# A change to a kernel

A Trainium2 kernel in raw Bass. Each change is traced through the code before it is run; then its result is given, and at the end why.

## The inputs

From the reference program:

~~~python
D_MODEL = 1024
BATCH = 1
SEQ = 512
DEPTH = 1
CHUNK = 64
N_META = 16
EPS = 1e-6
D_MIX = D_MODEL
M_HEADS = 4
M_HEAD_DIM = (D_MIX // 2) // M_HEADS
M_WIDTH = M_HEADS * M_HEAD_DIM
CONV_W = 4
F_HEADS = 8
F_HEAD_DIM = (D_MIX - M_WIDTH) // F_HEADS
F_WIDTH = F_HEADS * F_HEAD_DIM
Q_BLOCK = 128
PROJ_SIZES = (M_WIDTH, M_WIDTH, M_WIDTH, M_WIDTH, M_HEADS, M_HEADS, F_WIDTH, F_WIDTH, F_WIDTH, F_HEADS)
PROJ_DIM = 4 * M_WIDTH + 2 * M_HEADS + 3 * F_WIDTH + F_HEADS
PEER_HEADS = 8
N_KEYS = 128
N_EXPERTS = N_KEYS * N_KEYS
PEER_TOPK = 16
PEER_QDIM = 256
PEER_HALF = PEER_QDIM // 2
PEER_TOKEN_BLOCK = 128
D_FF = 2816
FOURIER_GROUPS = 8
FOURIER_GROUP_DIM = 64
D_FOURIER = FOURIER_GROUPS * FOURIER_GROUP_DIM
D_SCONV = 512
SCONV_WIDTH = 3
DN_HEADS = 4
DN_HEAD_DIM = 128
D_DN = DN_HEADS * DN_HEAD_DIM
DN_CONV_WIDTH = 3
N_BRANCH = 3
PROJ_SIZES_2 = (D_FOURIER, 3 * D_SCONV, 3 * D_DN, D_DN, 2 * DN_HEADS, 2 * DN_HEADS, N_BRANCH * D_MODEL)
def setup_inputs(seed=0):
    out = dict(first_inputs(seed))
    for name, value in second_inputs(seed + 1).items():
        if name != "x":
            out[name + "_2"] = value
    return out
def setup_inputs(seed=0):
    import zlib
    import numpy as np
    out = dict(_drawn_inputs(seed))
    spreads = {}
    factors = {'b_igate': 8.0,
     'm_out_norm': 4.64,
     'f_q_norm': 8.0,
     'f_k_norm': 8.0,
     'norm_ffn': 5.503,
     'dn_norm_2': 4.165}
    for name, (base, spread) in spreads.items():
        noise = np.random.default_rng([zlib.crc32(name.encode()), seed]).standard_normal(out[name].shape)
        drawn = base * np.exp(spread * noise) if base else spread * noise
        out[name] = __import__('jax').numpy.asarray(drawn.astype(out[name].dtype))
    for name, factor in factors.items():
        out[name] = (out[name] * factor).astype(out[name].dtype)
    return out
~~~

## The kernel

This version passes the check below. Parts that the changes do not touch are left out, as marked.

~~~python
from contextlib import ExitStack
import numpy as np
import concourse.bass as bass
from concourse import mybir
ALU = mybir.AluOpType
ACT = mybir.ActivationFunctionType
AX = mybir.AxisListType
F32 = mybir.dt.float32
F32R = mybir.dt.float32r
U32 = mybir.dt.uint32
P = 128
D = 1024
META = 16
T = 512
# ... lines 15 to 19 left out
TB = [(b * P, min(P, L - b * P)) for b in range((L + P - 1) // P)]
MH, FH, FD = 4, 8, 64
# ... lines 22 to 31 left out
WIDE = 512
# ... lines 33 to 85 left out
class Steps:
    def __init__(self, sem, names, looped=False):
        self.sem, self.names, self.looped = sem, list(names), looped
        self.index = {n: i for i, n in enumerate(self.names)}
        assert len(self.index) == len(self.names)
    def at(self, eng, name, turn=0):
        v = turn * len(self.names) + (self.index[name] + (1 if self.looped else 0))
        if not isinstance(v, int) or v > 0:
            eng.wait_ge(self.sem, v)
    def done(self, ins):
        ins.then_inc(self.sem, 1)
# ... lines 97 to 100 left out
    cols = w.shape[2]
# ... lines 102 to 111 left out
    cols = w.shape[2]
# ... lines 113 to 116 left out
class Splitter:
    def __init__(self, nc, e, name, parts=2, hi=None, lo=None):
        self.nc, self.e, self.base, self.parts = nc, e, e.base[name], parts
        self.cols = e.w[name].shape[2]
        self.h, self.l = hi, lo
    def hi(self, act, it, k, dst=None, free=None):
        e = self.e
        act.wait_ge(e.slot_full[k % SLOTS], it * 16 + 16 * ((self.base + k) // SLOTS + 1))
        act.wait_ge(e.tiles_used, it * SLOTS + (self.base + k + 5 - self.parts))
        self.nc.scalar.activation(self.h[:, k % self.parts, 0:self.cols], e.ring[:, k % SLOTS, 0:self.cols],
                                  ACT.Copy).then_inc(e.hi_done, 1)
    def lo(self, dve, it, k):
        e = self.e
        dve.wait_ge(e.hi_done, it * SLOTS + (self.base + k + 1))
# ... lines 131 to 133 left out
    def wait(self, pe, it, k):
        pe.wait_ge(self.e.lo_done, it * SLOTS + (self.base + k + 1))
# ... lines 136 to 154 left out
def phase_linear(nc, e, name, nxt, src, n, evac, parts):
# ... lines 156 to 159 left out
    def store(eng, it, k):
        eng.wait_ge(e.tiles_used, it * SLOTS + (wt.base + k + 5))
        evac[1](it, k, e.ps[:, 2 * k:2 * k + 2, 0:HL]).then_inc(taken, 1)
# ... lines 163 to 192 left out
def phase_norm(nc, e, tag, src, gain, dst, tail=None):
    by_act, by_dve, sum_done = e.sem(f"{tag}_by_act"), e.sem(f"{tag}_by_dve"), e.sem(f"{tag}_sum")
# ... lines 195 to 198 left out
    with nc.Block() as block:
        @block.scalar
        def _(act):
            for c in range(0, DC, 2):
                if c >= 4:
                    act.wait_ge(sum_done, c - 3)
                nc.scalar.activation(e.sq[:, c % 4], src[:, c], ACT.Square).then_inc(by_act, 1)
            act.wait_ge(sum_done, DC)
            nc.scalar.activation(halves(e.r0), e.ps[:, 0:2, 0:HL], ACT.Sqrt, bias=e.eps[:, 0:1],
                                 scale=1.0 / D).then_inc(by_act, 1)
            if tail is None:
                for c in range(DC):
                    act.wait_ge(by_dve, first + c + 1)
                    nc.scalar.activation(dst[0][:, c], tmp[:, c % 4], ACT.Copy).then_inc(by_act, 1)
        @block.tensor
        def _(pe):
            for c in range(DC):
                pe.wait_ge(by_dve if c % 2 else by_act, c // 2 + 1)
# ... lines 217 to 221 left out
        def _(dve):
            for c in range(1, DC, 2):
                if c >= 4:
                    dve.wait_ge(sum_done, c - 3)
                nc.vector.tensor_tensor(e.sq[:, c % 4], src[:, c], src[:, c], ALU.mult).then_inc(by_dve, 1)
            dve.wait_ge(by_act, first)
            nc.vector.reciprocal(e.r1, e.r0).then_inc(by_dve, 1)
            dve.wait_ge(by_dve, first)
            for c in range(DC):
                if tail is None and c >= 4:
                    dve.wait_ge(spent, c - 3)
                nc.vector.scalar_tensor_tensor(out=tmp[:, c % 4], in0=src[:, c], scalar=gain[:, c:c + 1], in1=e.r1,
                                               op0=ALU.mult, op1=ALU.mult).then_inc(by_dve, 1)
                if tail is not None:
                    dve.wait_ge(by_dve, first + c + 1)
# ... lines 237 to 239 left out
        def _(pool):
            if tail is None:
                for c in range(DC):
                    pool.wait_ge(by_act, first + c + 1)
                    nc.gpsimd.tensor_tensor(dst[1][:, c], tmp[:, c % 4], dst[0][:, c].bitcast(F32),
                                            ALU.subtract).then_inc(spent, 1)
def phase_split(nc, e, tag, src, dst):
    rounded = e.sem(f"{tag}_hi")
    with nc.Block() as block:
        @block.scalar
        def _(act):
            for i in range(len(src)):
                nc.scalar.activation(dst[0][:, i], src[i], ACT.Copy).then_inc(rounded, 1)
# ... lines 253 to 262 left out
def phase_head_norm(nc, e, tag, tiles, per, scale, gains, outs=None, mul=None):
# ... lines 264 to 267 left out
    rows = 16
    at = slice(SPREAD_AT, SPREAD_AT + rows)
    pick, spread = (e.c[f"{x}_pair" if per == 2 else f"{x}_all"] for x in ("pick", "spread"))
    with nc.Block() as block:
        @block.scalar
        def _(act):
# ... lines 274 to 278 left out
            nc.scalar.activation(halves(e.r0[at]), e.ps[at, 0:2, 0:HL], ACT.Sqrt, bias=e.eps[at, 0:1],
                                 scale=scale).then_inc(squares, 1)
# ... lines 281 to 298 left out
        def _(dve):
            dve.wait_ge(squares, n + 1)
            nc.vector.reciprocal(e.r1[at], e.r0[at]).then_inc(scaled, 1)
            for i in range(n):
                dve.wait_ge(sums, n + i + 1)
                r = e.ps[:, 2 + 2 * (i % 3):4 + 2 * (i % 3), 0:HL]
                for o, g in zip(outs[i] if outs else [tiles[i]], gains[i]):
                    ap = nc.vector.scalar_tensor_tensor(out=halves(o), in0=halves(tiles[i]), scalar=g, in1=r,
                                                        op0=ALU.mult, op1=ALU.mult)
                ap.then_inc(scaled, 1)
                if mul is not None and i % 2:
                    dve.wait_ge(scaled, i + 2)
                    nc.vector.tensor_tensor(tiles[i], tiles[i], mul[i], ALU.mult)
        @block.gpsimd
        def _(pool):
            for i in range(0, n if mul is not None else 0, 2):
                pool.wait_ge(scaled, i + 2)
                nc.gpsimd.tensor_tensor(tiles[i], tiles[i], mul[i], ALU.mult).then_inc(gated, 1)
def phase_conv_silu(nc, e, tag, tiles, taps):
    k = len(taps[0])
    st = [Steps(e.sem(f"{tag}{b}"), [f"tap{j}" for j in range(k)] + ["silu"]) for b in range(2)]
    with nc.Block() as block:
        @block.vector
        def _(dve):
            for i in range(len(tiles)):
                x, out, s = tiles[i], e.sq[:, i % 2], st[i % 2]
                for j, (d, w) in enumerate(taps[i]):
                    s.at(dve, f"tap{j}", i // 2)
                    if d == 0:
                        nc.vector.tensor_scalar(out, x, w, None, ALU.mult).then_inc(s.sem, 1)
                    else:
                        o = out[:, -d:L] if d < 0 else out[:, 0:L - d]
                        xi = x[:, 0:L + d] if d < 0 else x[:, d:L]
                        nc.vector.scalar_tensor_tensor(out=o, in0=xi, scalar=w, in1=o, op0=ALU.mult,
# ... lines 333 to 339 left out
def phase_values(nc, e, nxt, src, vt, parts):
    name = "w_v"
    out, taken = e.sem("v_out"), e.sem("v_taken")
    nb = len(TB)
    wt = Splitter(nc, e, name, 4, *parts)
    flat = src.flat
    with nc.Block() as block:
# ... lines 347 to 350 left out
        def _(pe):
            for it in range(2):
                wt.wait(pe, it, SLOTS - 1)
                for b, (t0, rows) in enumerate(TB):
# ... lines 355 to 365 left out
        def _(act):
            for k in range(SLOTS):
                wt.hi(act, 0, k)
            for it in range(2):
                for b, (t0, rows) in enumerate(TB):
                    if b < nb - 1:
                        act.wait_ge(out, it * (nb - 1) + b + 1)
                    else:
                        act.wait_ge(e.tiles_used, e.base[name] + SLOTS * (it + 1) + 4)
                    nc.scalar.activation(vt[0:rows, b, it * WIDE:(it + 1) * WIDE], e.ps[0:rows, b, :],
                                         ACT.Copy).then_inc(taken, 1)
# ... lines 377 to 391 left out
def phase_gates1(nc, e, src, g, raw, parts):
    st = Steps(e.sem("g1"), ["hi", "lo", "z", "bias", "abs", "exp", "ln", "min", "lf", "cum", "a", "runmax", "at", "evac"])
    with nc.Block() as block:
# ... lines 395 to 398 left out
        def _(pe):
# ... lines 400 to 408 left out
            for b, (t0, rows) in enumerate(TB):
# ... lines 410 to 415 left out
        def _(act):
            act.wait_ge(e.sems["wg1_in"], 16)
            nc.scalar.activation(parts[0], raw, ACT.Copy).then_inc(st.sem, 1)
            st.at(act, "bias")
            nc.scalar.activation(halves(g.raw), e.ps[0:16, 0:2, 0:HL], ACT.Identity,
                                 bias=e.p["bias1"][0:16]).then_inc(st.sem, 1)
            st.at(act, "abs")
            nc.scalar.activation(g.t1, g.raw, ACT.Abs).then_inc(st.sem, 1)
            st.at(act, "exp")
            nc.scalar.activation(g.t2, g.t1, ACT.Exp, scale=-1.0).then_inc(st.sem, 1)
            st.at(act, "ln")
            nc.scalar.activation(g.t1, g.t2, ACT.Ln, bias=e.one[0:16]).then_inc(st.sem, 1)
        @block.vector
        def _(dve):
# ... lines 430 to 436 left out
            nc.vector.tensor_tensor_scan(g.cum, e.ones_row[0:16], g.t2, 0.0, ALU.mult, ALU.add).then_inc(st.sem, 1)
# ... lines 438 to 443 left out
            st.at(dve, "evac")
            nc.vector.tensor_copy(g.acol[:, 0:4], e.ps[:, 4, 0:16].rearrange("p (b h) -> p b h", h=4))
            nc.vector.tensor_copy(g.acol[0:16, 4], e.ps[0:16, 4, 16:20]).then_inc(st.sem, 1)
def pieces(t0):
    return [(a, b) for a, b in ((t0, WIDE), (WIDE, L)) if a < b]
def counts(order):
    return {step: i + 1 for i, step in enumerate(order)}
def phase_mlstm(nc, e, g, q, k, vt, y):
    nb = len(TB)
    heads = range(MH)
    by_pe, by_act, by_dve = e.sem("ml_pe"), e.sem("ml_act"), e.sem("ml_dve")
    fills = [(h, x) for h in heads for x in ["nm"] + list(range(nb)) + ["guard"]]
    pe_order = []
    for u, (h, x) in enumerate(fills):
        pe_order.append(("fill", h, x))
        if x == "guard" and h == MH - 1:
            pe_order.append(("sum", h, nb - 1))
        elif x == "nm" and h:
            pe_order.append(("sum", h - 1, nb - 1))
        elif x in range(1, nb):
            pe_order.append(("sum", h, x - 1))
    act_order, dve_order = [("nm", 0)], [("diag", 0)]
    for h in heads:
        more = h + 1 < MH
        act_order += [("exp", h, sb) for sb in range(nb)] + [("guard", h)] + [("nm", h + 1)] * more + [("abs", h)]
        dve_order += ([("weigh", h, sb) for sb in range(nb)] + [("diag", h + 1)] * more +
                      [("max", h), ("recip", h), ("out", h)])
    pe_at, act_at, dve_at = counts(pe_order), counts(act_order), counts(dve_order)
    et, pt, nm = e.sq[:, 0:2], e.sq[:, 2:4], e.et
    num, den = 2048, 3072
    psf, c = e.psf, e.c
    slot = {f: 1024 * (u % 2) for u, f in enumerate(fills)}
    with nc.Block() as block:
        @block.tensor
        def _(pe):
            def fill(h, x):
                u, at = fills.index((h, x)), slot[h, x]
                if u >= 2:
                    h0, x0 = fills[u - 2]
                    if x0 in ("nm", "guard"):
                        pe.wait_ge(by_act, act_at[x0, h0])
                    else:
                        pe.wait_ge(by_dve, dve_at["weigh", h0, x0])
                if x == "nm":
                    for a, b in pieces(0):
                        mm = nc.tensor.matmul(psf[:, at + a:at + b], c["bc_nm"][0:4, h * P:(h + 1) * P],
                                              g.rmax[:, a:b])
                elif x == "guard":
                    for a, b in pieces(0):
                        nc.tensor.matmul(psf[:, at + a:at + b], c["bc_nm"][0:4, h * P:(h + 1) * P], g.rmax[:, a:b],
                                         start=True, stop=False)
                        mm = nc.tensor.matmul(psf[:, at + a:at + b], c["bc_nf"][0:16, h * P:(h + 1) * P],
                                              g.cum[:, a:b], start=False, stop=True)
                else:
                    t0, rows = TB[x]
                    for a, b in pieces(t0):
                        mm = nc.tensor.matmul(psf[0:rows, at + a:at + b], k[:, h, t0:t0 + rows], q[:, h, a:b])
                mm.then_inc(by_pe, 1)
            def add(h, sb):
                t0, rows = TB[sb]
                pe.wait_ge(by_dve, dve_at["weigh", h, sb])
                if sb == 0 and h:
                    pe.wait_ge(by_dve, dve_at["out", h - 1])
                last = sb == nb - 1
                for a, b in pieces(t0):
                    end = last if b == L else sb == nb - 2
                    nc.tensor.matmul(psf[:, num + a:num + b], vt[0:rows, sb, h * P:(h + 1) * P],
                                     pt[0:rows, sb % 2, a:b], start=(sb == 0), stop=end)
                    mm = nc.tensor.matmul(psf[:, den + a:den + b], c["ones"][0:rows], pt[0:rows, sb % 2, a:b],
                                          start=(sb == 0), stop=end)
                mm.then_inc(by_pe, 1)
            for what, h, x in pe_order:
                if what == "fill":
# ... lines 517 to 520 left out
        def _(act):
            def maxima(h):
                act.wait_ge(by_pe, pe_at["fill", h, "nm"])
                if h:
                    act.wait_ge(by_dve, dve_at["diag", h - 1])
                at = slot[h, "nm"]
                nc.scalar.activation(nm, psf[:, at:at + L], ACT.Copy).then_inc(by_act, 1)
            maxima(0)
            for h in heads:
                for sb, (t0, rows) in enumerate(TB):
                    act.wait_ge(by_dve, dve_at["weigh", h, sb - 2] if sb >= 2 else dve_at["diag", h])
                    if h and sb < 2:
                        act.wait_ge(by_dve, dve_at["weigh", h - 1, nb - 1])
                    ex = nc.scalar.activation(et[0:rows, sb % 2, t0:t0 + rows], e.dg[0:rows, t0:t0 + rows], ACT.Exp,
                                              bias=g.acol[0:rows, sb, h:h + 1])
                    if t0 + rows < L:
                        act.wait_ge(by_act, act_at["nm", h])
                        ex = nc.scalar.activation(et[0:rows, sb % 2, t0 + rows:L], nm[0:rows, t0 + rows:L],
                                                  ACT.Exp, bias=g.acol[0:rows, sb, h:h + 1])
                    ex.then_inc(by_act, 1)
                at = slot[h, "guard"]
                act.wait_ge(by_pe, pe_at["fill", h, "guard"])
                if h:
                    act.wait_ge(by_dve, dve_at["out", h - 1])
                nc.scalar.activation(e.r0, psf[:, at:at + L], ACT.Exp).then_inc(by_act, 1)
                if h + 1 < MH:
                    maxima(h + 1)
                act.wait_ge(by_pe, pe_at["sum", h, nb - 1])
                nc.scalar.activation(e.r1, psf[:, den:den + L], ACT.Abs).then_inc(by_act, 1)
        @block.vector
        def _(dve):
            def diagonal(h):
                dve.wait_ge(by_act, act_at["nm", h])
                for t0, rows in TB:
                    dg = nc.vector.tensor_tensor(e.dg[0:rows, t0:t0 + rows], nm[0:rows, t0:t0 + rows],
                                                 c["below"][0:rows, 0:rows], ALU.add)
                dg.then_inc(by_dve, 1)
            diagonal(0)
            for h in heads:
                for sb, (t0, rows) in enumerate(TB):
                    dve.wait_ge(by_act, act_at["exp", h, sb])
                    dve.wait_ge(by_pe, pe_at["fill", h, sb])
                    if sb >= 2 or h:
                        dve.wait_ge(by_pe, pe_at[("sum", h, sb - 2) if sb >= 2 else ("sum", h - 1, nb - 1)])
                    at = slot[h, sb]
                    nc.vector.scalar_tensor_tensor(out=pt[0:rows, sb % 2, t0:L], in0=psf[0:rows, at + t0:at + L],
                                                   scalar=float(P) ** -0.5, in1=et[0:rows, sb % 2, t0:L],
                                                   op0=ALU.mult, op1=ALU.mult).then_inc(by_dve, 1)
                if h + 1 < MH:
                    diagonal(h + 1)
                dve.wait_ge(by_act, act_at["abs", h])
                nc.vector.tensor_tensor(e.r0, e.r0, e.r1, ALU.max).then_inc(by_dve, 1)
                dve.wait_ge(by_dve, dve_at["max", h])
                nc.vector.reciprocal(e.r1, e.r0).then_inc(by_dve, 1)
# ... lines 575 to 593 stand in the diff
                    diag = z == t0 + rows
                    nc.tensor.matmul(o, qz[:, h, t0:t0 + rows], k[:, h // 2, a:z], start=True, stop=False)
                    mm = nc.tensor.matmul(o, c["bc_fox"][0:16, h * P:h * P + rows], g.cum[:, a:z], start=False,
                                          stop=not diag)
# ... lines 598 to 631 stand in the diff
                                             c["ident"][0:rows, 0:rows])
# ... lines 633 to 683 stand in the diff
        e.sem(x) for x in ("keys_in", "q_done", "scored", "ranked", "dropped"))
    wt = Splitter(nc, e, name, 2, *w)
    n, nb = 2 * PH, T // P
    loops = n // SLOTS
    with nc.Block() as block:
        @block.sync
        def _(sp):
            sp.dma_start(keys, e.w["keys"]).then_inc(keys_in, 16)
            stream(e, sp, name, nxt)
        @block.tensor
        def _(pe):
            pe.sem_inc(q_done, SLOTS)
            pe.sem_inc(dropped, SLOTS)
            pe.sem_inc(scored, SLOTS)
            def query(it, k):
                wt.wait(pe, it, k)
                pe.wait_ge(q_done, it * SLOTS + (k + 1))
                for c in range(DC):
                    for j, (part, lhsT) in enumerate(((0, wt.h), (1, wt.h), (0, wt.l))):
                        mm = nc.tensor.matmul(e.ps[:, k % SLOTS, :], lhsT[:, k % 2, c * P:(c + 1) * P],
                                              src[part][:, c, META:L], start=(c == 0 and j == 0),
                                              stop=(c == DC - 1 and j == 2))
                mm.then_inc(e.tiles_used, 1)
            def scores(it, k):
                pe.wait_ge(q_done, it * SLOTS + (k + 1 + SLOTS))
                pe.wait_ge(dropped, it * SLOTS + (k + 1))
                for b in range(nb):
                    mm = nc.tensor.matmul(e.ps[:, 4 + k, b * P:(b + 1) * P], q[:, k, b * P:(b + 1) * P],
                                          keys[:, it * SLOTS + k])
                mm.then_inc(scored, 1)
            def tile(it, k, more):
                if more:
                    query(it, k + 1)
                scores(it, k)
            query(0, 0)
            pe.wait_ge(keys_in, 16)
            run_tiles(pe, loops, tile)
        @block.scalar
        def _(act):
            wt.hi(act, 0, 0)
            def tile(it, k, more):
                if more:
                    wt.hi(act, it, k + 1)
                act.wait_ge(e.tiles_used, it * SLOTS + (wt.base + k + 5))
                act.wait_ge(scored, it * SLOTS + (k + 1))
                nc.scalar.activation(q[:, k], e.ps[:, k, :], ACT.Copy).then_inc(q_done, 1)
# ... lines 730 to 760 left out
def phase_topk(nc, e, val, idx, idxf, k):
    names = ["cand", "max1", "idx1", "drop", "max2", "idx2", "split", "cvt", "change", "choose", "ranks",
             "eq", "exp", "mul", "red", "recip", "gate", "turn", "tevac"]
    nb = T // P
    st = [Steps(e.sem(f"topk{b}"), names) for b in range(2)]
    psf, c = e.psf, e.c
    with nc.Block() as block:
        @block.tensor
        def _(pe):
            for n in range(nb):
                s, base = st[n % 2], (n % 2) * 2048
                s.at(pe, "turn", n // 2)
                for j, x in enumerate((k[n % 2].row, k[n % 2].col, k[n % 2].gate)):
                    mm = nc.tensor.transpose(psf[:, base + j * P:base + (j + 1) * P],
# ... lines 775 to 777 left out
        def _(act):
            def turned(n):
                s = st[n % 2]
                s.at(act, "tevac", n // 2)
                for j, x in enumerate((e.rowT, e.colT, e.gateT)):
                    base = (n % 2) * 2048 + j * P
                    cp = nc.scalar.activation(x[:, n * P:(n + 1) * P], psf[:, base:base + P], ACT.Copy)
                cp.then_inc(s.sem, 1)
            for n in range(nb):
                s, b = st[n % 2], k[n % 2]
                s.at(act, "exp", n // 2)
                nc.scalar.activation(b.gate, b.gate, ACT.Exp).then_inc(s.sem, 1)
                if n:
                    turned(n - 1)
            turned(nb - 1)
        @block.gpsimd
        def _(pool):
            for n in range(nb):
# ... lines 796 to 798 left out
                for j, x in enumerate((b.eq_row, b.eq_col)):
                    ins = nc.gpsimd.tensor_tensor(
                        x, x, ids[:, :, j].unsqueeze(2).broadcast_to([P, PH, TOPK, TOPK]), ALU.mult)
                ins.then_inc(s.sem, 1)
        @block.vector
        def _(dve):
# ... lines 805 to 810 left out
            def rank(n):
# ... lines 812 to 843 left out
                V.scalar_tensor_tensor(out=a2, in0=a1, scalar=float(CA), in1=a2, op0=ALU.is_ge, op1=ALU.mult)
                V.scalar_tensor_tensor(out=b2, in0=a1, scalar=float(CA), in1=b2, op0=ALU.is_ge,
                                       op1=ALU.mult).then_inc(s.sem, 1)
# ... lines 847 to 854 left out
            def gates(n):
                s, b, u = st[n % 2], k[n % 2], n // 2
                s.at(dve, "red", u)
                V.tensor_reduce(b.row, b.eq_row, AX.X, ALU.add)
                V.tensor_reduce(b.col, b.eq_col, AX.X, ALU.add)
                V.tensor_reduce(b.tot, b.gate, AX.X, ALU.add).then_inc(s.sem, 1)
                s.at(dve, "recip", u)
                V.reciprocal(b.rec, b.tot).then_inc(s.sem, 1)
                s.at(dve, "gate", u)
                V.tensor_tensor(b.gate, b.gate, b.rec.unsqueeze(2).broadcast_to([P, PH, TOPK]),
                                ALU.mult).then_inc(s.sem, 1)
# ... lines 866 to 874 left out
def phase_gate_table(nc, e, b):
# ... lines 876 to 880 left out
    with nc.Block() as block:
        @block.vector
        def _(dve):
            with dve.Fori(0, turns) as it:
                for k in range(GR):
                    dve.wait_ge(outer, it * GR + (k + 1))
                    for t in range(GT):
                        col = it * (GR * GT) + (k * GT + t)
                        oh = nc.vector.tensor_scalar(b.rows[:, k, t], e.c["iota"], e.rowT[:, bass.ds(col, 1)],
                                                     e.gateT[:, bass.ds(col, 1)], ALU.is_equal, ALU.mult)
# ... lines 891 to 932 left out
        def _(act):
            act.sem_inc(stored, GR)
            def columns(it, n):
                act.wait_ge(outer, it * GR + (n + 1))
                for t in range(GT):
                    col = it * (GR * GT) + (n * GT + t)
                    off = nc.scalar.activation(b.cols[:, n % GR, t], e.c["iota"], ACT.Abs,
                                               bias=e.colT[:, bass.ds(col, 1)], scale=-1.0)
                off.then_inc(act_offset, 1)
                act.wait_ge(act_offset, it * (GR // 4) + (n // 4 + 1))
                nc.scalar.activation(b.cols[:, n % GR], b.cols[:, n % GR], ACT.Relu, bias=e.one,
                                     scale=-1.0).then_inc(hot_act, 1)
            columns(0, 1)
            columns(0, 5)
            for blk in range(nblk):
                if blk >= 2:
                    act.wait_ge(saved[blk % 2], 16 * (blk // 2))
                def body(it, more):
                    for k in range(GR):
                        act.wait_ge(outer, it * GR + (blk * GN + k + GR + 1))
                        nc.scalar.activation(
                            b.table[:, blk % 2].rearrange("p i t -> p t i")[:, bass.ds(it * (GR * GT) + k * GT, GT), :],
                            e.ps[:, k, :].rearrange("p (t i) -> p t i", t=GT), ACT.Copy).then_inc(stored, 1)
# ... lines 956 to 968 left out
def phase_experts(nc, e, nxt, x, b):
    name = "w_uv"
    hidden_done, gelu_done, weighed, rounded, ready, mixed, added = (
        e.sem(x) for x in ("hidden_done", "gelu_done", "weighed", "w_rounded", "w_ready", "mixed", "added"))
    g_in = [e.sem(f"g_in{p}") for p in range(2)]
    base = e.base[name]
    ng = NK // 2
    def hi(act, it, k, dst):
        act.wait_ge(e.slot_full[k % SLOTS], it * 32 + 16 * ((base + k) // SLOTS + 1))
        nc.scalar.activation(dst, e.ring[:, k % SLOTS, 0:D], ACT.Copy).then_inc(e.hi_done, 1)
    def lo(dve, it, k, dst, high):
        dve.wait_ge(e.hi_done, it * 8 + (base + k + 1))
# ... lines 981 to 987 left out
    with nc.Block() as block:
# ... lines 989 to 999 left out
        def _(pe):
            pe.sem_inc(mixed, 16)
            def hidden(it, p):
                for k in range(2):
                    pe.wait_ge(e.lo_done, it * 8 + (base + 4 * p + k + 1 - (2 if p else 0)))
# ... lines 1005 to 1011 left out
            def mix(it, p, last):
                pe.wait_ge(e.lo_done, it * 8 + (base + 4 * p + (4 if last else 6)))
                pe.wait_ge(ready, it * 4 + (2 * p + 2 + 4))
                for o in range(DC):
                    pe.wait_ge(added, it * 16 + (8 * p + o + 1))
                    col = slice(o * P, (o + 1) * P)
                    for i in range(2):
                        for j, (v, w) in enumerate(((b.vh, b.wh), (b.vh, b.wl), (b.vl, b.wh))):
                            mm = nc.tensor.matmul(e.ps[:, 4 + o % 4, :], v[:, 2 * p + i, col], w[:, 2 * p + i],
                                                  start=(i == 0 and j == 0), stop=(i == 1 and j == 2))
                    mm.then_inc(mixed, 1)
# ... lines 1023 to 1028 left out
            pe.wait_ge(mixed, ng * DC + 16)
# ... lines 1030 to 1032 left out
        def _(act):
# ... lines 1034 to 1039 left out
            def round_w(it, p):
                for k in range(2):
                    act.wait_ge(weighed, it * 4 + (2 * p + k + 1 + 4))
                    if k == 0:
                        act.wait_ge(mixed, it * 16 + (8 * p + 8))
                    nc.scalar.activation(b.wh[:, 2 * (p % 2) + k], b.gelu[:, k], ACT.Copy).then_inc(rounded, 1)
# ... lines 1046 to 1054 left out
            def body(it, p, last, more):
                act.wait_ge(mixed, it * 16 + (8 * p + 8))
# ... lines 1057 to 1066 left out
        def _(dve):
# ... lines 1068 to 1070 left out
            def weigh(it, p):
                dve.wait_ge(g_in[p % 2], it * 16 + 16 * (p // 2 + 1))
                for k in range(2):
                    dve.wait_ge(gelu_done, it * 4 + (2 * p + k + 5))
                    y = b.gelu[:, k].rearrange("p (b t) -> p b t", t=GB)
                    nc.vector.tensor_tensor(y, y, b.g[:, p % 2, :, k], ALU.mult).then_inc(weighed, 1)
# ... lines 1077 to 1081 left out
            def add(it, p, o):
                dve.wait_ge(mixed, it * 16 + (8 * p + o + 17))
# ... lines 1084 to 1113 left out
def phase_ffn_up(nc, e, name, nxt, src, g, parts):
# ... lines 1115 to 1118 left out
    with nc.Block() as block:
# ... lines 1120 to 1130 left out
        def _(act):
            act.sem_inc(a_taken, 2)
            wt.hi(act, 0, 0)
            def tile(it, k, more):
# ... lines 1135 to 1137 left out
                if k % 2 == 0:
                    act.wait_ge(e.tiles_used, it * SLOTS + (wt.base + k + 5))
# ... lines 1140 to 1142 left out
                else:
                    act.wait_ge(b_taken, it * 2 + (j + 3))
                    nc.scalar.activation(g[0][:, it * 2 + j], prod[:, j], ACT.Copy).then_inc(rounded, 1)
            run_tiles(act, loops, tile)
        @block.vector
        def _(dve):
            dve.sem_inc(b_taken, 2)
            wt.lo(dve, 0, 0)
            def tile(it, k, more):
# ... lines 1152 to 1154 left out
                if k % 2:
                    dve.wait_ge(e.tiles_used, it * SLOTS + (wt.base + k + 5))
                    dve.wait_ge(a_taken, it * 2 + (j + 3))
                    dve.wait_ge(spent, it * 2 + (j + 1))
                    nc.vector.tensor_tensor(halves(prod[:, j]), e.ps[:, 4 * j + 2:4 * j + 4, 0:HL],
                                            halves(act_of[:, j]), ALU.mult).then_inc(b_taken, 1)
# ... lines 1161 to 1169 left out
def phase_sconv(nc, e, z):
    w = e.p["sconv"]
    st = [Steps(e.sem(f"sconv{b}"), ["mul", "t1", "t0", "t2", "out"]) for b in range(2)]
# ... lines 1173 to 1194 left out
def phase_fourier(nc, e, z, dl, pm):
    loaded, one, one_out = e.sem("dft_in"), e.sem("dft_1"), e.sem("dft_1out")
    two, two_out = e.sem("dft_2"), e.sem("dft_2out")
    items = [(b, i) for b in range(len(TB)) for i in range(4)]
    cs = e.consts[:, CONST_COLS["dft_c"][0]:CONST_COLS["dft_c"][0] + 2 * P]
    with nc.Block() as block:
# ... lines 1201 to 1204 left out
        def _(pe):
# ... lines 1206 to 1211 left out
            pe.wait_ge(one_out, len(items))
# ... lines 1213 to 1223 left out
        def _(act):
            for n, (b, i) in enumerate(items):
                rows = TB[b][1]
                act.wait_ge(one, n + 1)
                nc.scalar.activation(pm[0:rows, b, i], e.ps[0:rows, n % 4, 0:2 * P], ACT.Copy).then_inc(one_out, 1)
            for i in range(4):
                act.wait_ge(two, i + 1)
                nc.scalar.activation(halves(z[:, i]), e.ps[:, 4 + 2 * (i % 2):6 + 2 * (i % 2), 0:HL],
                                     ACT.Copy).then_inc(two_out, 1)
def phase_gates2(nc, e, src, g, raw, parts):
    st = Steps(e.sem("g2"), ["hi", "lo", "z", "raw", "alog", "sig", "abs", "exp", "ln", "pos", "sp", "g", "cum", "back", "cols",
                             "evac", "ecol", "nbeta", "nbe"])
    with nc.Block() as block:
# ... lines 1237 to 1251 left out
        def _(act):
            act.wait_ge(e.sems["wg2_in"], 16)
            nc.scalar.activation(parts[0], raw, ACT.Copy).then_inc(st.sem, 1)
            A = nc.scalar.activation
            st.at(act, "raw")
            A(halves(g.raw), e.ps[0:16, 0:2, 0:HL], ACT.Identity, bias=e.p["dt"][0:16]).then_inc(st.sem, 1)
            st.at(act, "alog")
            A(g.ea, e.p["alog"][0:16], ACT.Exp).then_inc(st.sem, 1)
# ... lines 1260 to 1264 left out
            A(g.t2, g.t1, ACT.Exp, scale=-1.0).then_inc(st.sem, 1)
            st.at(act, "ln")
            A(g.t1, g.t2, ACT.Ln, bias=e.one[0:16]).then_inc(st.sem, 1)
            st.at(act, "ecol")
            A(g.nbe, g.gcol, ACT.Exp).then_inc(st.sem, 1)
        @block.vector
        def _(dve):
# ... lines 1272 to 1279 left out
            V.tensor_scalar(g.t1, g.t2, g.ea, -1.0, ALU.mult, ALU.mult).then_inc(st.sem, 1)
# ... lines 1281 to 1296 left out
            V.tensor_scalar(g.nbcol, g.bcol, -1.0, None, ALU.mult).then_inc(st.sem, 1)
            st.at(dve, "nbe")
            V.tensor_tensor(g.nbe, g.nbe, g.nbcol, ALU.mult).then_inc(st.sem, 1)
def phase_deltanet(nc, e, g, z, w, out):
# ... lines 1301 to 1303 left out
    st = [Steps(e.sem(f"dn{d}"), names, looped=True) for d in range(2)]
# ... lines 1305 to 1308 left out
    at = {}
# ... lines 1310 to 1449 left out
def phase_merge(nc, e, name, nxt, src, y, out, tmp, first, parts):
# ... lines 1451 to 1454 left out
    with nc.Block() as block:
# ... lines 1456 to 1468 left out
        def _(act):
            wt.hi(act, 0, 0)
            def tile(it, k, more):
                if more:
                    wt.hi(act, it, k + 1)
                act.wait_ge(e.tiles_used, it * SLOTS + (wt.base + k + 5))
# ... lines 1475 to 1479 left out
        def _(dve):
            dve.sem_inc(done, 2)
            wt.lo(dve, 0, 0)
            def tile(it, k, more):
# ... lines 1484 to 1488 left out
                if first:
                    nc.vector.tensor_tensor(halves(o), halves(tmp[:, k % 2]), z, ALU.mult).then_inc(done, 1)
                else:
                    nc.vector.tensor_tensor(halves(tmp[:, k % 2]), halves(tmp[:, k % 2]), z,
                                            ALU.mult).then_inc(prod, 1)
# ... lines 1494 to 1502 left out
    def __init__(self, region, at=0):
# ... lines 1504 to 1543 left out
def hybrid_kernel(nc, w, out, stop=None):
    with ExitStack() as ctx:
        e = Env()
        e.w, e.sems = w, {}
        def sem(name):
            e.sems[name] = ctx.enter_context(nc.semaphore(name))
            return e.sems[name]
# ... lines 1551 to 1554 left out
        e.sem = sem
# ... lines 1556 to 1567 left out
        e.psf = e.ps.rearrange("p b n -> p (b n)")
# ... lines 1569 to 1573 left out
        e.base, nxt = {}, {}
        at = 0
        for i, (name, n, _) in enumerate(STREAMS):
# ... lines 1577 to 1598 left out
        with ExitStack() as outer:
# ... lines 1600 to 1616 left out
            with ExitStack() as inner:
                sb = space(inner)
                a = Arena(sb("attend", FH * L + len(TB) * 4 * P + 5 * L + 2 * len(TB) * P + 8))
                qz = a.take(FH, L)
                yt = a.take(len(TB), 4 * P)
# ... lines 1622 to 1647 left out
        with ExitStack() as outer:
            hn = Pair(space(outer), "hn2", DC)
            phase_norm(nc, e, "n2", e.h, e.p["norm_ffn"], hn)
            with ExitStack() as mid:
                sb = space(mid)
                turned = sb("turned", 3, T)
# ... lines 1654 to 1813 left out
        for at, p in parts:
# ... lines 1815 to 1884 left out
~~~

## The check

Each version is built for the chip and then run in the instruction-level simulator with its race detector on. The run must end, and the outputs must be finite and agree with the reference within bounds. A version can fail by a data race, a semaphore race, a deadlock, NaN or inf, wrong values, a read of memory that it has not written, or a refusal by the build. The simulator fills memory that was never written with NaN and refuses most reads of bytes that still belong to an earlier tile. The race detector takes semaphore waits and drains, with what follows from them, as order. Queue order serves between TensorE's matmuls and transposes, except in the row-tile case below; on another engine it does not order a compute instruction's write after an earlier compute instruction's read, whatever the distance. It also counts as data races, when nothing orders them, two engines on one PSUM bank and 32-partition quadrant, reads included; two matmuls from different row tiles of one tiling mode into one bank and quadrant; and two Pool instructions in which different Q7 cores both read or both write the same 16 partitions, the cores being counted from each operand's start partition. A wait on an engine's compute instruction covers its earlier compute instructions. Most reads of SBUF or PSUM bytes last written under another tensor's name are refused, padding included.

## Change 1, to the kernel above

~~~diff
--- before.py
+++ after.py
@@ -575,19 +575,29 @@
                 dve.wait_ge(by_dve, dve_at["recip", h])
                 nc.vector.tensor_tensor(y[:, h], psf[:, num:num + L], e.r1, ALU.mult).then_inc(by_dve, 1)
 def phase_fox(nc, e, g, qz, k, vt, yt, yT):
-    st = [Steps(e.sem(f"fox{b}"), ["scores", "max", "neg", "exp", "recip", "turn", "evac", "mix", "out"])
-          for b in range(2)]
     items = [(h, b) for b in range(len(TB)) for h in range(FH)]
+    ni = len(items)
     scale = float(FD) ** -0.5
     psf, c = e.psf, e.c
+    by_pe, by_act, by_dve = e.sem("fox_pe"), e.sem("fox_act"), e.sem("fox_dve")
+    pe_order, act_order, dve_order = [], [], []
+    for n in range(-1, ni + 1):
+        pe_order += [(x, m) for x, m in (("scores", n + 1), ("mix", n - 1), ("turn", n)) if 0 <= m < ni]
+        act_order += [(x, m) for x, m in (("exp", n + 1), ("evac", n)) if 0 <= m < ni]
+        dve_order += [(x, m) for x, m in (("max", n + 1), ("neg", n + 1), ("recip", n), ("out", n - 1)) if 0 <= m < ni]
+    pe_at, act_at, dve_at = counts(pe_order), counts(act_order), counts(dve_order)
     tr = Steps(e.sem("fox_turn"), ["turn", "evac"])
+    turned = 2048
+    def place(n):
+        h, b = items[n]
+        return h, b, TB[b][0], TB[b][1], (n % 2) * 1024, 3072 + (n % 2) * WIDE
     with nc.Block() as block:
         @block.tensor
         def _(pe):
             def scores(n):
-                (h, b), s, base = items[n], st[n % 2], (n % 2) * 2048
-                t0, rows = TB[b]
-                s.at(pe, "scores", n // 2)
+                h, b, t0, rows, base, _ = place(n)
+                if n >= 2:
+                    pe.wait_ge(by_act, act_at["exp", n - 2])
                 for a, z in [(x, y) for x, y in ((0, WIDE), (WIDE, L)) if x < t0 + rows]:
                     z = min(z, t0 + rows)
                     o = psf[0:rows, base + a:base + z]
@@ -598,34 +608,38 @@
                     if diag:
                         mm = nc.tensor.matmul(psf[0:rows, base + t0:base + t0 + rows], c["ident"][0:rows, 0:rows],
                                               c["above"][0:rows, 0:rows], start=False, stop=True)
-                mm.then_inc(s.sem, 1)
+                mm.then_inc(by_pe, 1)
             def turn(n):
-                (h, b), s, base = items[n], st[n % 2], (n % 2) * 2048 + 1024
-                s.at(pe, "turn", n // 2)
-                rows = TB[b][1]
+                h, b, t0, rows, _, _ = place(n)
+                pe.wait_ge(by_act, act_at["exp", n])
+                if n:
+                    pe.wait_ge(by_act, act_at["evac", n - 1])
                 for j in range(b + 1):
                     cols = TB[j][1]
-                    mm = nc.tensor.transpose(psf[0:cols, base + j * P:base + j * P + rows],
+                    mm = nc.tensor.transpose(psf[0:cols, turned + j * P:turned + j * P + rows],
                                              e.fp[0:rows, n % 2, j * P:j * P + cols], c["ident"][0:rows, 0:rows])
-                mm.then_inc(s.sem, 1)
+                mm.then_inc(by_pe, 1)
             def mix(n):
-                (h, b), s, base = items[n], st[n % 2], (n % 2) * 2048
-                s.at(pe, "mix", n // 2)
-                rows = TB[b][1]
+                h, b, t0, rows, _, base = place(n)
+                pe.wait_ge(by_act, act_at["evac", n])
+                if n >= 2:
+                    pe.wait_ge(by_dve, dve_at["out", n - 2])
                 for j in range(b + 1):
                     cols = TB[j][1]
                     mm = nc.tensor.matmul(psf[0:rows, base:base + FD], e.fpT[0:cols, n % 2, j, 0:rows],
                                           vt[0:cols, j, WIDE + h * FD:WIDE + (h + 1) * FD],
                                           start=(j == 0), stop=(j == b))
-                mm.then_inc(s.sem, 1)
-            for n in range(0, len(items), 2):
-                for f in (scores, turn, mix):
-                    f(n)
-                    f(n + 1)
+                mm.then_inc(by_pe, 1)
+            for what, n in pe_order:
+                if what == "scores":
+                    scores(n)
+                elif what == "turn":
+                    turn(n)
+                else:
+                    mix(n)
             for i in range(4):
                 if i == 0:
-                    for s in st:
-                        pe.wait_ge(s.sem, len(s.names) * (len(items) // 2))
+                    pe.wait_ge(by_dve, len(dve_order))
                 tr.at(pe, "turn", i)
                 for b, (t0, rows) in enumerate(TB):
                     mm = nc.tensor.transpose(psf[:, t0:t0 + rows], yt[0:rows, b, i * P:(i + 1) * P],
@@ -633,51 +647,55 @@
                 mm.then_inc(tr.sem, 1)
         @block.scalar
         def _(act):
-            for n0 in range(0, len(items), 2):
-                for n in (n0, n0 + 1):
-                    (h, b), s, base = items[n], st[n % 2], (n % 2) * 2048
-                    t0, rows = TB[b]
-                    s.at(act, "exp", n // 2)
-                    nc.scalar.activation(e.fp[0:rows, n % 2, 0:t0 + rows], psf[0:rows, base:base + t0 + rows], ACT.Exp,
-                                         bias=e.fmx[0:rows, n % 2, 1:2], scale=scale,
-                                         accum_out=e.fmx[0:rows, n % 2, 2:3]).then_inc(s.sem, 1)
-                for n in (n0, n0 + 1):
-                    (h, b), s, base = items[n], st[n % 2], (n % 2) * 2048 + 1024
-                    t0, rows = TB[b]
-                    s.at(act, "evac", n // 2)
-                    if b:
-                        cp = nc.scalar.activation(e.fpT[:, n % 2, 0:b, 0:rows],
-                                                  psf[:, base:base + b * P].rearrange("p (j t) -> p j t", t=P)[:, :, 0:rows],
-                                                  ACT.Copy)
-                    cp = nc.scalar.activation(e.fpT[0:rows, n % 2, b, 0:rows], psf[0:rows, base + t0:base + t0 + rows],
-                                              ACT.Copy)
-                    cp.then_inc(s.sem, 1)
+            def exp(n):
+                h, b, t0, rows, base, _ = place(n)
+                act.wait_ge(by_dve, dve_at["neg", n])
+                if n >= 2:
+                    act.wait_ge(by_pe, pe_at["turn", n - 2])
+                nc.scalar.activation(e.fp[0:rows, n % 2, 0:t0 + rows], psf[0:rows, base:base + t0 + rows], ACT.Exp,
+                                     bias=e.fmx[0:rows, n % 2, 1:2], scale=scale,
+                                     accum_out=e.fmx[0:rows, n % 2, 2:3]).then_inc(by_act, 1)
+            def evac(n):
+                h, b, t0, rows, _, _ = place(n)
+                act.wait_ge(by_pe, pe_at["turn", n])
+                if n >= 2:
+                    act.wait_ge(by_pe, pe_at["mix", n - 2])
+                if b:
+                    nc.scalar.activation(e.fpT[:, n % 2, 0:b, 0:rows],
+                                         psf[:, turned:turned + b * P].rearrange("p (j t) -> p j t", t=P)[:, :, 0:rows],
+                                         ACT.Copy)
+                nc.scalar.activation(e.fpT[0:rows, n % 2, b, 0:rows], psf[0:rows, turned + t0:turned + t0 + rows],
+                                     ACT.Copy).then_inc(by_act, 1)
+            for what, n in act_order:
+                if what == "exp":
+                    exp(n)
+                else:
+                    evac(n)
             for i in range(4):
                 tr.at(act, "evac", i)
                 nc.scalar.activation(yT[:, i], psf[:, 0:L], ACT.Copy).then_inc(tr.sem, 1)
         @block.vector
         def _(dve):
-            for n0 in range(0, len(items), 2):
-                for n in (n0, n0 + 1):
-                    (h, b), s, base = items[n], st[n % 2], (n % 2) * 2048
-                    t0, rows = TB[b]
-                    m = e.fmx[0:rows, n % 2]
-                    s.at(dve, "max", n // 2)
-                    nc.vector.tensor_reduce(m[:, 0:1], psf[0:rows, base:base + t0 + rows], AX.X, ALU.max).then_inc(s.sem, 1)
-                    s.at(dve, "neg", n // 2)
-                    nc.vector.tensor_scalar(m[:, 1:2], m[:, 0:1], -scale, None, ALU.mult).then_inc(s.sem, 1)
-                for n in (n0, n0 + 1):
-                    (h, b), s = items[n], st[n % 2]
-                    rows = TB[b][1]
-                    m = e.fmx[0:rows, n % 2]
-                    s.at(dve, "recip", n // 2)
-                    nc.vector.reciprocal(m[:, 3:4], m[:, 2:3]).then_inc(s.sem, 1)
-                for n in (n0, n0 + 1):
-                    (h, b), s, base = items[n], st[n % 2], (n % 2) * 2048
-                    rows = TB[b][1]
-                    s.at(dve, "out", n // 2)
-                    nc.vector.tensor_scalar(yt[0:rows, b, h * FD:(h + 1) * FD], psf[0:rows, base:base + FD],
-                                            e.fmx[0:rows, n % 2, 3:4], None, ALU.mult).then_inc(s.sem, 1)
+            for what, n in dve_order:
+                h, b, t0, rows, base, mixed = place(n)
+                m = e.fmx[0:rows, n % 2]
+                if what == "max":
+                    dve.wait_ge(by_pe, pe_at["scores", n])
+                    nc.vector.tensor_reduce(m[:, 0:1], psf[0:rows, base:base + t0 + rows], AX.X,
+                                            ALU.max).then_inc(by_dve, 1)
+                elif what == "neg":
+                    dve.wait_ge(by_dve, dve_at["max", n])
+                    nc.vector.tensor_scalar(m[:, 1:2], m[:, 0:1], -scale, None, ALU.mult).then_inc(by_dve, 1)
+                elif what == "recip":
+                    dve.wait_ge(by_act, act_at["exp", n])
+                    if n >= 2:
+                        dve.wait_ge(by_dve, dve_at["out", n - 2])
+                    nc.vector.reciprocal(m[:, 3:4], m[:, 2:3]).then_inc(by_dve, 1)
+                else:
+                    dve.wait_ge(by_pe, pe_at["mix", n])
+                    dve.wait_ge(by_dve, dve_at["recip", n])
+                    nc.vector.tensor_scalar(yt[0:rows, b, h * FD:(h + 1) * FD], psf[0:rows, mixed:mixed + FD],
+                                            m[:, 3:4], None, ALU.mult).then_inc(by_dve, 1)
 def phase_queries(nc, e, nxt, src, w, keys, q, val, idx, rest):
     name = "w_pq"
     keys_in, q_done, scored, ranked, dropped = (
~~~

### Trace

1. The hunks, in order.
 - Header of `phase_fox`: the two `Steps` semaphores fox0/fox1 give way to `fox_pe`, `fox_act`, `fox_dve`, with three order lists and `counts`. `turned = 2048`. `place(n)` gives score base `(n % 2) * 1024` and mix base `3072 + (n % 2) * WIDE`.
 - PE: `scores`, `turn` and `mix` get explicit waits, new PSUM bases and the `pe_order` loop. The final transposes wait on `by_dve`.
 - ACT: `exp` and `evac` follow `act_order`; they touch `e.fp`, `e.fpT` and `e.fmx` columns 1 and 2.
 - DVE: max, neg, recip and out follow `dve_order`; they touch `e.fmx` columns 0 to 3 and `yt`.

2. Counts. L is META + T = 528, so TB has five blocks, the last of 16 rows, and ni = 8 * 5 = 40. For n = -1 to 40, scores takes m = n+1 (0 to 39), turn m = n, and mix m = n-1, reaching 39 at n = 40. Each list holds every item once: PE 120, ACT 80, DVE 160. Each function puts one `then_inc` on its last instruction, or on its only one. In `evac` the optional first copy has none and the second always has one. The tables therefore match the increments. The keys are distinct tuples.

3. First trips, for deadlock.
 - n=-1: PE scores0; DVE max0 (by_pe 1), neg0 (by_dve 1); ACT exp0 (by_dve>=2).
 - n=0: PE scores1, turn0 (by_act>=1). DVE max1, neg1, recip0. ACT exp1 (by_dve>=4), evac0 (turn0, by_pe>=3).
 - n=1: PE scores2 (exp0), mix0 (evac0, by_act>=3), turn1 (exp1 and evac0). DVE max2, neg2, recip1, out0 (mix0, recip0). ACT exp2 (neg2, turn0), evac1 (turn1).
 - n=2: scores3 (exp1), mix1 (evac1), turn2 (exp2, evac1); exp3 (neg3, turn1); evac2 (turn2, mix0); recip2 (exp2, out0); out1 (mix1).

4. Middle trip n=20: scores21 needs exp19, mix19 needs evac19 and out17, turn20 needs exp20 and evac19. All are from trips up to 19. Then max21 needs scores21, exp21 needs neg21 and turn19, evac20 needs turn20 and mix18, recip20 needs exp20 and out18, and out19 needs mix19 and recip19. Every wait points to an earlier trip or to something earlier in this trip's chain. Last trips: n=39 has mix38, turn39, evac39, recip39, out38; n=40 has mix39 (evac39, out37) and out39. No cycle exists.

5. PSUM ranges. One bank is 512 fp32. Scores use 0..527 (banks 0, 1) or 1024..1551 (banks 2, 3). Turns use 2048 to at most 2048+4*128+16 = 2576 (banks 4, 5). Mix uses 3072..3135 (bank 6) or 3584..3647 (bank 7). `psf` spans eight banks, 4096 columns. No region shares a bank with another, and no single matmul crosses one: the score pieces split at 512 and the transposes start at multiples of 128.

6. Can PE meet a reader in a bank? Scores n writes the banks that max n-2 and exp n-2 read. It waits for exp n-2, which waited for neg n-2, which waited for max n-2: closed. Exp n reads after `dve_at["neg", n]`, so max n has finished reading those banks: no ACT/DVE collision. Turn n rewrites banks 4 and 5 behind `act_at["evac", n - 1]`, which also covers the uncounted first copy as an earlier ACT instruction. Mix n rewrites its bank behind out n-2, and out n waits for mix n. Mix n in bank 6 beside out n-1 in bank 7 is legal, since the Trainium skill states that different banks do not collide.

7. Accumulation bits. The Trainium skill's PSUM page says a first matmul clears bits over its whole bank on the touched quadrants. Could a transpose or another start now clear an open group? The mix chain j=0..b runs in one call in bank 6 or 7, where nothing else writes. Each score piece finishes inside its own loop turn: piece 0 in the even base bank, piece 1 in the next. The diagonal addition closes the piece it extends (b=3: z=512=t0+rows; b=4: only the z=528 piece). Mix sits between scores and turn, never inside a group.

8. `e.fp` and `e.fpT`. Exp n writes fp slot n%2; its last reader is turn n-2, waited for by `pe_at["turn", n - 2]`. Turn n reads columns 0..t0+rows-1, exactly what exp n wrote, behind `act_at["exp", n]`. Evac n overwrites fpT slot n%2 after `pe_at["mix", n - 2]`. Mix n reads `[0:cols, ..., j, 0:rows]`. For j<b cols is 128 and the first copy wrote 128 partitions; for j=b the second wrote rows by rows. With b=4 the first copy reads 16 columns from each of four blocks, all written by turn. With b=0 only the second copy runs. No unwritten byte is read.

9. The `fmx` columns, where queue order does not protect a write after a read.
 - Column 0: max n overwrites what neg n-2 read. Chain: neg n-2 -> exp n-2 (by_dve wait) -> scores n (by_act wait) -> max n (by_pe wait). Closed.
 - Column 1: neg n overwrites the bias of exp n-2; the same chain through scores n and max n orders it.
 - Column 2: exp n's `accum_out` overwrites what recip n-2 read. Is recip n-2 before neg n? Trip n-2 holds recip n-2 and trip n-1 holds neg n, so the wait on neg n covers it. For n=2, recip0 is position 5 and neg2 position 7: closed.
 - Column 3: recip n overwrites what out n-2 read; `dve_at["out", n - 2]` stands directly before it. Out n waits for `dve_at["recip", n]`, so the same-engine read is guarded too.

10. Could a semaphore race come from two writers? Only PE increments `fox_pe`, only ACT `fox_act`, only DVE `fox_dve`. The skill pages give ACT and DVE strict FIFO and PE matmuls completing in program order, so a count names one prefix. `tr` keeps its alternating PE/ACT steps.

11. Tail. `pe.wait_ge(by_dve, len(dve_order))` is 160, met by out39. Out39 waited for mix39, which waited for evac39, the last ACT step of the main part. Banks 0 and 1 are idle, since exp38 precedes evac39, and all of `yt` is written. Then turn i and evac i alternate: turn 1 waits for `tr` at 2, evac 0 for 1.

12. Operands and names. `rows`, `t0`, `h` used by the retained score lines come from `place(n)`; `b` does too. `mixed` is DVE's name for the mix base. No tensor grows. One more semaphore is taken; the total number is not printed, while the hardware has 256. The `Block` boundary before the phase is unchanged, and its early unwaited accesses (scores0, scores1, turn0, mix0, mix1) rest on it.

13. Weighing. No fault was found. The riskiest new access is max n overwriting column 0 (and neg n column 1) without a direct wait. It is closed by `pe.wait_ge(by_act, act_at["exp", n - 2])` in `scores`, followed by DVE's wait on `pe_at["scores", n]`. Next is the single transpose region, closed by `act_at["evac", n - 1]`. The forecast is a pass, with a small remainder for the semaphore total in unprinted lines.

Verdict before the run: it passes the check (chance of passing: 93 in 100).

### Result

The version passed the check.

## Why change 1 passed

A near version failed with a data race:

~~~text
RaceCondition: Single-core race (core 0)
WRITE(attend) without proper synchronization with prior op READ(attend) which is DVE instruction #315, but this WRITE is only synchronized with DVE instructions through #313.
Prior Instruction I-3255 : DVE TensorScalarPtr wait:S[fox_dve]>=152 out=[dt.float32@attend_set+6592:[[10712, 16], [1, 64]]] in=[dt.float32@ps_set+3584:[[4096, 16], [1, 64]], dt.float32@attend_set+9127:[[10712, 16], [1, 1]]] op0=AluOpType.mult reverse0=False op1=AluOpType.bypass reverse1=False apply_transpose=False is_tensor_scalar_addr=False is_scalar_tensor_tensor=False is_tensor_tensor_scan=False negate_second_output=False  update:S[fox_dve]++1
[cut]
~~~

From that version to this one:

~~~diff
--- before.py
+++ after.py
@@ -689,4 +689,6 @@
                 elif what == "recip":
                     dve.wait_ge(by_act, act_at["exp", n])
+                    if n >= 2:
+                        dve.wait_ge(by_dve, dve_at["out", n - 2])
                     nc.vector.reciprocal(m[:, 3:4], m[:, 2:3]).then_inc(by_dve, 1)
                 else:
~~~

The easiest place to break was column 3 of `e.fmx`: `recip` n writes `m[:, 3:4]` in the slot that `out` n-2 reads as its scalar. The deciding rule is the check's: on the Vector engine, queue order does not order a write after an earlier read. The passing version keeps it with `dve.wait_ge(by_dve, dve_at["out", n - 2])`.

The near version lacks only that wait. Its message names the reader: I-3255, waiting for `fox_dve` 152, on 16 partitions, from PSUM offset 3584. `dve_order` gives `("recip", 37)` position 152, so this is `out` 37, position 157. The message does not print the writer; it is likely `recip` 39, position 158. That instruction waits for `exp` 39, which waited for `neg` 39, position 155. This is two short of 157, as #313 is of #315.

In trips 2 to 38 another wait would have served. `neg` n+1 stands before `recip` n and waits for `max` n+1, which follows `out` n-2, and a wait on an engine's compute instruction covers its earlier compute instructions. In trip 39 the filter `0 <= m < ni` drops `max` 40 and `neg` 40, and only the added wait remains.

On a chip. No chip run of this version is shown, and a pass in the simulator leaves that open.

The trace in hindsight. The forecast was right. Step 9 decided it: it closes column 3 with `dve_at["out", n - 2]`, the very wait the near version lacks. It does not say that this wait is indispensable only at the last `recip`, n = 39.

Step 12 is false in "early unwaited accesses (scores0, scores1, turn0, mix0, mix1)". Only `scores` 0 and 1 lack a wait; `turn` 0 waits for `exp` 0, and `mix` 0 and 1 wait for `evac` 0 and 1.

Step 13 names column 0 as riskiest; the near version's run shows that column 3 breaks when its line is missing. The semaphore total, left open in step 12 because its lines are not printed, is settled for this build by the pass.

To carry over. When a software-pipelined order replaces per-item step semaphores, check each reused scratch column's write after read on the same Vector engine, above all in the last trips, where the instructions whose waits gave cover by accident are filtered out.
